# A change to a kernel

A Trainium2 kernel in Tile. Each change is traced through the code before it is run; then its result is given, and at the end why.

## The inputs

From the reference program:

~~~python
D_MODEL = 2048
BATCH = 1
SEQ = 512
DEPTH = 1
PLE_DIM = 256
A_HEADS = 16
A_KV_GROUPS = 4
A_REP = A_HEADS // A_KV_GROUPS
HEAD_DIM = 64
A_WIDTH = A_HEADS * HEAD_DIM
A_KV_WIDTH = A_KV_GROUPS * HEAD_DIM
CMP_LEN = 32
CMP_STRIDE = 16
CMP_RATIO = CMP_LEN // CMP_STRIDE
SEL_BLOCK = 64
SEL_TOP_N = 16
WINDOW = 512
Q_BLOCK = 128
FORCE_BONUS = 1000.0
B_WIDTH = D_MODEL // 2
B_GROUPS = 8
B_GROUP_DIM = B_WIDTH // B_GROUPS
B_CHUNK = 128
N_BRANCHES = 2
NEG = -1e30
EPS = 1e-6
IN_SPLITS = [A_WIDTH,
             6 * A_KV_WIDTH,
             3 * A_HEADS,
             A_WIDTH,
             2 * B_WIDTH,
             B_WIDTH,
             N_BRANCHES * D_MODEL]
IN_WIDTH = int(sum(IN_SPLITS))
SPLIT_IDX = [int(c) for c in np.cumsum(IN_SPLITS)[:-1]]
kernel_name = "hybrid_nsa_gmlp_gated_block"
_drawn_inputs = setup_inputs
def setup_inputs(seed: int = 0) -> dict:
    key = jax.random.key(seed)
    ks = jax.random.split(key, 24)
    f32 = jnp.float32
    nrm = lambda k, shape, sc: jax.random.normal(k, shape, f32) * sc
    L = DEPTH
    return {
        "x": nrm(ks[0], (BATCH, SEQ, D_MODEL), 1.0),
        "p": nrm(ks[1], (DEPTH, BATCH, SEQ, PLE_DIM), 1.0),
        "norm_g": 1.0 + nrm(ks[2], (L, D_MODEL), 0.05),
        "w_in": nrm(ks[3], (L, D_MODEL, IN_WIDTH), D_MODEL ** -0.5),
        "cmp_pe_k": nrm(ks[4], (L, CMP_LEN, HEAD_DIM), 0.1),
        "cmp_w1_k": nrm(ks[5], (L, CMP_LEN, HEAD_DIM, HEAD_DIM), (CMP_LEN * HEAD_DIM) ** -0.5),
        "cmp_w2_k": nrm(ks[6], (L, HEAD_DIM, HEAD_DIM), HEAD_DIM ** -0.5),
        "cmp_pe_v": nrm(ks[7], (L, CMP_LEN, HEAD_DIM), 0.1),
        "cmp_w1_v": nrm(ks[8], (L, CMP_LEN, HEAD_DIM, HEAD_DIM), (CMP_LEN * HEAD_DIM) ** -0.5),
        "cmp_w2_v": nrm(ks[9], (L, HEAD_DIM, HEAD_DIM), HEAD_DIM ** -0.5),
        "ln_v_g": 1.0 + nrm(ks[10], (L, B_WIDTH), 0.05),
        "ln_v_b": nrm(ks[11], (L, B_WIDTH), 0.02),
        "sgu_w": nrm(ks[12], (L, B_GROUPS, B_CHUNK, B_CHUNK), B_CHUNK ** -0.5),
        "sgu_b": 1.0 + nrm(ks[13], (L, B_GROUPS, B_CHUNK), 0.05),
        "w_up_a": nrm(ks[14], (L, A_WIDTH, D_MODEL), A_WIDTH ** -0.5),
        "w_up_b": nrm(ks[15], (L, B_WIDTH, D_MODEL), B_WIDTH ** -0.5),
        "w_out": nrm(ks[16], (L, D_MODEL, D_MODEL), D_MODEL ** -0.5),
        "w_ple": nrm(ks[17], (L, PLE_DIM, D_MODEL), PLE_DIM ** -0.5),
        "w_ple_gate": nrm(ks[18], (L, D_MODEL, D_MODEL), D_MODEL ** -0.5),
        "final_g": 1.0 + nrm(ks[19], (D_MODEL,), 0.05),
    }
def setup_inputs(seed=0):
    import zlib
    import numpy as np
    out = dict(_drawn_inputs(seed))
    spreads = {}
    factors = {'norm_g': 2.693,
     'cmp_pe_k': 8.0,
     'cmp_w1_k': 4.451,
     'cmp_w2_k': 4.421,
     'cmp_pe_v': 21.044,
     'ln_v_g': 8.0,
     'ln_v_b': 33.621,
     'sgu_b': 6.026}
    for name, (base, spread) in spreads.items():
        noise = np.random.default_rng([zlib.crc32(name.encode()), seed]).standard_normal(out[name].shape)
        drawn = base * np.exp(spread * noise) if base else spread * noise
        out[name] = __import__('jax').numpy.asarray(drawn.astype(out[name].dtype))
    for name, factor in factors.items():
        out[name] = (out[name] * factor).astype(out[name].dtype)
    return out
~~~

## The kernel

This version passes the check below. Parts that the changes do not touch are left out, as marked.

~~~python
import math
from collections import deque
from contextlib import ExitStack
from functools import partial
import numpy as np
import concourse.bass as bass
import concourse.tile as tile
from concourse import mybir
from concourse._compat import with_exitstack
from concourse.masks import make_identity
F32 = mybir.dt.float32
F32R = mybir.dt.float32r
# ... lines 13 to 17 left out
P = 128
S = 512
D = 2048
TT = S // P
KT = D // P
HEADS = 16
GROUPS = 4
HD = 64
NCMP = 32
EPS = 1e-6
MASKED = -3.0e32
C_Q, C_KV, C_G, C_ZA, C_UV, C_ZB, C_M = 0, 1024, 2560, 2608, 3632, 5680, 6704
# ... lines 30 to 43 stand in the diff
                      pe_k, w1_k, w2_k, pe_v, w1_v, w2_v, ln_g, ln_b, sgu_w, sgu_b,
                      w_up_a, w_up_b, w_out, w_ple, w_ple_gate, final_g, out):
    nc = tc.nc
    x, out = x[0], out[0]
    p = p[0, 0]
    norm_g, w_in, ln_g, ln_b, sgu_w, sgu_b = norm_g[0], w_in[0], ln_g[0], ln_b[0], sgu_w[0], sgu_b[0]
    pe_k, w1_k, w2_k, pe_v, w1_v, w2_v = pe_k[0], w1_k[0], w2_k[0], pe_v[0], w1_v[0], w2_v[0]
    w_up_a, w_up_b, w_out, w_ple, w_ple_gate = w_up_a[0], w_up_b[0], w_out[0], w_ple[0], w_ple_gate[0]
    ctx.enter_context(tc.manual_schedule())
    const = ctx.enter_context(tc.tile_pool(name="const", bufs=1))
    stream = ctx.enter_context(tc.tile_pool(name="stream", bufs=3))
    acts = ctx.enter_context(tc.tile_pool(name="acts", bufs=1))
    psum = ctx.enter_context(tc.tile_pool(name="psum", bufs=2, space=PSUM))
    def bank(kind, name):
        return psum.tile([P, 512], F32, tag=kind, name=name)
    ident = const.tile([P, P], F32, name="ident")
# ... lines 60 to 70 left out
    ob_h = acts.tile([P, 8, S], F32R, name="ob_h")
    ob_l = acts.tile([P, 8, S], F32R, name="ob_l")
    actp = ctx.enter_context(tc.tile_pool(name="actp", bufs=1, side="right"))
    parts_of = {"h": {}, "l": {}}
    def new_part(i, q, dtype=F32R):
# ... lines 76 to 80 left out
    sums_of = {"5": [ob_h[:, 4 * q:4 * q + 4] for q in range(2)], "6": [ob_l[:, 4 * q:4 * q + 4] for q in range(2)],
               "3": [None, None]}
    def sum_part(p, k, sl):
        if isinstance(k, slice):
            return sums_of[p][k.start // 4][:, k.start % 4:k.start % 4 + k.stop - k.start, sl]
        return sums_of[p][k // 4][:, k % 4, sl]
    def act_h(k, sl=slice(None)):
        return act_part("h", k, sl)
    def act_l(k, sl=slice(None)):
        return act_part("l", k, sl)
# ... lines 91 to 94 left out
    deferred = []
# ... lines 96 to 100 left out
    def high(hi, src, scale=None):
        if scale is None:
            nc.scalar.copy(hi, src)
        else:
            nc.scalar.mul(hi, src, scale)
    def low(hi, lo, src, scale=None):
        if scale is None:
            nc.vector.tensor_tensor(out=lo, in0=src, in1=hi.bitcast(F32), op=ALU.subtract)
        else:
            nc.vector.scalar_tensor_tensor(out=lo, in0=src, scalar=scale, in1=hi.bitcast(F32),
                                           op0=ALU.mult, op1=ALU.subtract)
    def split(hi, lo, src, scale=None, later=False):
        high(hi, src, scale)
        if later:
            deferred.append(lambda: low(hi, lo, src, scale))
        else:
            low(hi, lo, src, scale)
    jobs, subs, loads = [], [], []
    background = deque()
    rings = {"raw": 3, "b11": 4, "b12": 4}
    ring_loads = {tag: [] for tag in rings}
    last_sub, before = [], []
# ... lines 123 to 129 left out
    def weights(job, k, n, c0):
        return job.w[k * P:(k + n) * P, c0:c0 + job.cols].rearrange("(k p) c -> p k c", p=P)
    def add_job(job):
        jobs.append(job)
        if job.kind == "S":
            half, c2 = job.kt // 2, job.c2
            ld = {}
# ... lines 137 to 147 stand in the diff
            return
        first = 0
        while first < job.kt:
            n = min(job.per_load, job.kt - first)
            li = add_load("raw", weights(job, first, n, job.c0), n, job.cols)
            for k in range(first, first + n, job.per_sub):
                last_sub[li] = len(subs)
                subs.append((job, k, min(job.per_sub, first + n - k), (li, first)))
            first += n
    raw, parts = {}, {}
    state = {"loads": 0, "sum": 0, "high": 0, "low": 0, "ahead": 0, "more": 1, "pops": 2, "due": 0}
    def load_to(i):
        while state["loads"] <= min(i, len(loads) - 1):
            tag, src, n, cols = loads[state["loads"]]
            if tag == "raw":
                t = stream.tile([P, n, cols], F32, tag="raw", name="raw")
# ... lines 164 to 176 left out
    quad = {}
    def sum_to(i):
        while state["sum"] <= min(i, len(subs) - 1):
            job, p, j, ld = subs[state["sum"]]
            state["sum"] += 1
            if job.kind != "S" or p not in "5674":
                continue
            b = {tag: raw[ld[tag, j]] for tag in ("b11", "b12") + {"6": ("b22",), "4": ("b21",)}.get(p, ())}
            o, x, y = {"5": ("b12", "b12", "b11"), "6": ("b12", "b22", "b12"),
                       "7": ("b11", "b12", "b11"), "4": ("b12", "b21", "b12")}[p]
            nc.vector.tensor_tensor(out=b[o], in0=b[x], in1=b[y], op=ALU.subtract)
# ... lines 188 to 194 stand in the diff
            h = state["high"]
            job, k, n, ld = subs[h]
            if h > (i if job.kind == "S" else i + more):
                break
            sum_to(h)
            if job.kind == "S":
                hi = quad["pool"].tile([P, 2, job.cols], F32R, tag="hs", name="hs", bufs=3)
            elif k >= job.kt - job.tail:
                hi = f_tiles["tail"]("h", k - job.kt + job.tail)
            else:
                hi = stream.tile([P, n, job.cols], F32R, tag="hi", name="hi", bufs=4)
# ... lines 206 to 210 left out
        while state["low"] <= min(i, len(subs) - 1):
            job, k, n, ld = subs[state["low"]]
# ... lines 213 to 216 left out
                pt[1] = f_tiles["tail"]("l", k - job.kt + job.tail)
            else:
                pt[1] = stream.tile([P, n, job.cols], F32R, tag="lo", name="lo")
# ... lines 220 to 223 left out
    def pop():
        state["due"] += state["pops"]
        while state["due"] >= 1:
            state["due"] -= 1
            if background:
                background.popleft()()
    def gemm():
        si = 0
        for job in jobs:
            if job.kind == "S":
# ... lines 234 to 240 stand in the diff
                    hi, lo, _ = parts.pop(si)
                    si += 1
                    b = BANK_OF[p]
                    if b not in sets:
                        sets[b] = [bank(job.banks[b], f"ps_{job.name}{b}{t}") for t in range(2)]
                    for i in range(2):
                        k = 2 * j + i
                        st, sp = k == 0 and p in "152", k == half - 1
                        for t in range(2):
# ... lines 250 to 252 left out
                            nc.tensor.matmul(o, ah, hi[:, i], start=st, stop=False, skip_group_check=go)
                            nc.tensor.matmul(o, ah, lo[:, i], start=False, stop=False, skip_group_check=go)
                            nc.tensor.matmul(o, al, hi[:, i], start=False, stop=sp, skip_group_check=go)
                            if not (i and t):
# ... lines 257 to 262 stand in the diff
                continue
            if job.kind == "T":
                ps = bank("g", "ps_" + job.name)
            else:
                ps = [bank(b, f"ps_{job.name}{t}") for t, b in enumerate(job.banks)]
            k = 0
            while k < job.kt - job.tail:
                flush()
                split_to(si + state["ahead"] + (k if job.tail else 0), state["more"])
                pop()
                n = subs[si][2]
                hi, lo, _ = parts.pop(si)
                for j in range(n):
                    ah, al = job.act(k)
                    st, sp = k == 0, k == job.kt - 1
# ... lines 278 to 320 left out
    def fill(n):
        for _ in range(n):
            next(run, None)
    def finish(name):
        while name not in done:
            next(run)
        flush()
    ph_ab = ExitStack()
    ph_o = ExitStack()
    mid = o32 = None
    def h_act(k):
        return act_h(k), act_l(k)
    def kk(b, g):
        return g * 2 + b
    def evac_k(b, a):
        def f(ps):
            g0, g1 = kk(b, 2 * a), kk(b, 2 * a + 1)
            lo_r, up_r = slice(0, 64), slice(64, 128)
            for dst, srow, g in ((lo_r, lo_r, g0), (up_r, up_r, g1), (up_r, lo_r, g0), (lo_r, up_r, g1)):
                nc.scalar.copy(ob_h[dst, g], ps[srow])
            for dst, srow, g in ((lo_r, lo_r, g0), (up_r, up_r, g1), (up_r, lo_r, g0), (lo_r, up_r, g1)):
# ... lines 342 to 357 stand in the diff
            for hh in range(2):
                h = 2 * ft + hh
                sc = 0.125 / SLOPE[h]
                q = mid.tile([P, S], F32R, tag="qs", name=f"qs{h}", bufs=6)
                a = slice(64 * hh, 64 * hh + 64)
                b = slice(64 - 64 * hh, 128 - 64 * hh)
                high(q[a], ps[a], sc)
                (later if hh else deferred.append)(lambda q=q, a=a, b=b, sc=sc: low(q[a], q[b], ps[a], sc))
# ... lines 366 to 390 left out
    vs_b, vw_b = ("t", "t", "s", "s"), ("o", "o", "t", "t")
    tok = {}
    def evac_c(which, a):
        def f(ps):
            th, tl = (tok[i][:, :, which] for i in "hl")
            src = ps.rearrange("p (n o e) -> p e o n", n=NCMP, o=8)
            halves = slice(0, 64), slice(64, 128)
            part = [(halves[e], halves[r], 2 * a + r, e) for r in range(2) for e in range(2)]
            for dst, srow, g, e in part:
                nc.scalar.copy(th[dst, :, g, :NCMP], src[srow, e])
            def rest():
                for dst, srow, g, e in part:
                    nc.vector.tensor_tensor(out=tl[dst, :, g, :NCMP], in0=src[srow, e],
                                            in1=th[dst, :, g, :NCMP].bitcast(F32), op=ALU.subtract)
            deferred.append(rest)
        return f
    pl_in, ple_t = {}, {}
    dram = ctx.enter_context(tc.tile_pool(name="dram", bufs=1, space=bass.MemoryType.DRAM))
    spill = dram.tile([S, D], F32, name="spill")
# ... lines 410 to 415 stand in the diff
            o = pl_in["out"][:, cg]
            for t in ((0, 1, 2, 3), (2, 3, 0, 1))[cg % 4 == 2]:
                if "dddd dddd aaaa adad".split()[cg][t] == "a":
# ... lines 419 to 424 left out
    for cg in range(4):
        job = Job(f"pl{cg}", "N", w_ple, 512 * cg, 512, 2, lambda k: (pl_in["h"][:, k], pl_in["l"][:, k]),
                  evac_ple(cg), (xs, ys)[cg % 2])
        if cg == 0:
# ... lines 429 to 449 stand in the diff
        return slice(t * P, t * P + P), slice(c, c + 512)
    def later(f):
        deferred.append(lambda: deferred.append(f))
    def evac_u(c):
        def f(ps):
            for t in range(TT):
                tag, bufs = (("v", 2), ("v", 2), ("g0", 1), ("g1", 1))[t]
# ... lines 457 to 460 left out
    def part_act(p, k, t):
        sl = slice(t * P, t * P + P)
        if p in "124":
            k, sl = k + 8 * (p != "1"), slice(t * P + 256 * (p == "4"), t * P + 256 * (p == "4") + P)
            return act_h(k, sl), act_l(k, sl)
        if p == "7":
            sl = slice(t * P + 256, t * P + 256 + P)
            return act_h(k, sl), act_l(k, sl)
        return sum_part(p, k, sl), sum_part(p, k, slice(t * P + 256, t * P + 256 + P))
    def evac_quad(final, place=None, tiles=True):
        keep = {}
        def e(p, ps):
            if p in "156":
                tag, pool, bufs = {"1": ("s1", quad["pool"], 2), "5": ("hi", stream, 4), "6": ("lo", stream, 3)}[p]
                keep[p] = [pool.tile([P, 512], F32, tag=tag, name="keep" + p, bufs=bufs) for _ in range(2)]
                for t in range(2):
                    nc.scalar.copy(keep[p][t], ps[t])
            elif p in "372":
                other, row, c = {"3": ("6", 0, 512), "7": ("5", 2, 512), "2": ("1", 0, 0)}[p]
                for t in range(2):
                    o = keep[other][t]
                    if place:
                        o = place(row + t, c)
                        nc.vector.tensor_tensor(out=o, in0=ps[t], in1=keep[other][t], op=ALU.add)
                        if final:
                            later(lambda o=o: final(o, o))
                        continue
                    nc.vector.tensor_tensor(out=o, in0=ps[t], in1=o, op=ALU.add)
                    later(lambda o=o, t=t: final(row + t, c, o, o))
            else:
                for t in range(2):
                    if place:
                        (final or nc.scalar.copy)(place(2 + t, 0), ps[t])
                        continue
                    final(2 + t, 0, stream.tile([P, 512], F32, tag="hi", name="c21", bufs=4) if tiles else None, ps[t])
        return e
# ... lines 497 to 504 left out
        nc.scalar.activation(g, src, AF.Tanh, scale=0.5)
# ... lines 506 to 581 left out
        sl = x2_tiles[cg][:, t]
# ... lines 583 to 589 left out
        nc.scalar.activation(o, src, AF.Tanh, scale=0.5)
# ... lines 591 to 596 left out
        sl = ple_add(cg, t, sg_tiles[cg][:, t])
        deferred.append(lambda: nc.scalar.activation(sg_tiles[cg][:, t], sl, AF.Square, accum_out=ss[:, t, cg:cg + 1]))
    def final_weigh(cg, t):
        sl = x2_tiles[cg][:, t]
        nc.vector.tensor_tensor(out=sl, in0=sl, in1=f_tiles["fg"][:, 512 * cg:512 * cg + 512], op=ALU.mult)
    waiting = [lambda: final_weigh(2, TT - 1)]
    def evac_last(ps, t):
# ... lines 604 to 610 left out
        sg = stream.tile([P, 512], F32, tag="hi", name="sg", bufs=4)
        nc.scalar.activation(sg, ps[t], AF.Tanh, scale=0.5)
        nc.scalar.activation(warm, eps_t, AF.Sqrt)
        sl = ple_add(3, t, sg)
        nc.scalar.activation(sg, sl, AF.Square, accum_out=ss[:, t, 3:4])
        last = t == TT - 1
# ... lines 617 to 623 left out
        def put(cg):
            c = slice(512 * cg, 512 * cg + 512)
            rows, o = out[t * P:t * P + P, c], x2_tiles[cg][:, t]
# ... lines 627 to 641 left out
        if not last:
            nc.scalar.activation(warm, eps_t, AF.Tanh)
    def gate_act(p, k, t):
        if p != "7":
            return part_act(p, k, t)
        sl = slice(t * P, t * P + P)
        return tuple(s3x[k // 4][:, k % 4, slice(sl.start + o, sl.stop + o)] for o in (0, 256))
    s3x = []
# ... lines 650 to 655 stand in the diff
        pl_in["out"] = xin.tile([P, 4, TT, 512], F32, name="ple", bufs=1)
        p_nat = xin.tile([P, TT, 256], F32, name="p_nat", bufs=1)
        pl_in["h"], pl_in["l"] = ob_h[:, 0:2], ob_l[:, 0:2]
        sq = ob_h[:, 4:8].rearrange("p f t -> p (f t)")
        g_row = xin.tile([KT, P], F32, name="g_row", bufs=1)
        g_col = xin.tile([P, KT], F32, name="g_col", bufs=1)
        st = xin.tile([P, TT, 2], F32, name="st", bufs=1)
# ... lines 663 to 677 left out
        def scale(t):
            nc.vector.reciprocal(st[:, t, 0:1], st[:, t, 1:2])
            nc.vector.tensor_scalar(out=xt[t], in0=xt[t], scalar1=st[:, t, 0:1], scalar2=None, op0=ALU.mult)
        banks = {}
# ... lines 682 to 722 left out
        for k in range(4, KT, 2):
# ... lines 724 to 728 left out
            turned(k + 1)
            fill(2)
        state["more"] = 1
# ... lines 732 to 745 stand in the diff
    nc.gpsimd.iota(b0, pattern=[[1, S]], base=-384, channel_multiplier=-1, allow_small_or_imprecise_dtypes=True)
    nc.gpsimd.affine_select(out=b0, in_=b0, pattern=[[-1, S]], compare_op=ALU.is_ge, fill=MASKED,
                            base=384, channel_multiplier=1)
    nc.gpsimd.iota(c0, pattern=[[-P, TT], [16, NCMP]], base=31, channel_multiplier=-1,
                   allow_small_or_imprecise_dtypes=True)
    nc.gpsimd.affine_select(out=c0, in_=c0, pattern=[[P, TT], [-16, NCMP]], compare_op=ALU.is_ge, fill=MASKED,
                            base=-31, channel_multiplier=1)
    nc.gpsimd.memset(cm, 1.0)
    nc.gpsimd.affine_select(out=cm, in_=cm, pattern=[[-16, NCMP]], compare_op=ALU.is_ge, fill=0.0,
                            base=-31, channel_multiplier=1)
    with tc.tile_pool(name="cmp", bufs=1) as cmp:
        w1t, pet = {}, {}
        for i in "hl":
            tok[i] = cmp.tile([P, 8, 2, GROUPS, NCMP + 2], F32R, name="tok" + i)
            nc.gpsimd.memset(tok[i].bitcast(F32)[:, :, :, :, NCMP:], 0.0)
            w1t[i] = cmp.tile([P, 16, 2, HD], F32R, name="w1" + i)
        w2t = o32[:, 4, 256:384].rearrange("p (i e) -> p i e", i=2)
        for n, pe in enumerate((pe_k, pe_v)):
            pet[n] = cmp.tile([NCMP, 2, HD], F32, name=f"pe{n}")
            for i in range(2):
                nc.gpsimd.dma_start(pet[n][:, i], pe)
        w1r = [o32[:, 2 * n:2 * n + 2].rearrange("p a (m e) -> p (a m) e", e=HD) for n in range(2)]
        for n, w1 in enumerate((w1_k, w1_v)):
            nc.gpsimd.dma_start(w1r[n], w1.rearrange("l d e -> (l d) e").rearrange("(m p) e -> p m e", p=P))
# ... lines 770 to 776 stand in the diff
            src = b[:, :NCMP].rearrange("p (s o e) -> p e o s", s=2, o=8)
            for e, rows in enumerate((slice(0, 64), slice(64, 128))):
                h, l = (tok[i][rows, :, n, 0, NCMP:] for i in "hl")
                nc.vector.tensor_copy(h, src[rows, e])
# ... lines 781 to 790 stand in the diff
            th, tl = (tok[i][:, m % 8].rearrange("p s g n -> p (s g n)") for i in "hl")
            wh, wl = (w1t[i][:, m].rearrange("p s e -> p (s e)") for i in "hl")
            nc.tensor.matmul(o, wh, th, start=st, stop=False)
            nc.tensor.matmul(o, wh, tl, start=False, stop=False)
            nc.tensor.matmul(o, wl, th, start=False, stop=sp)
            if m == 7:
                nc.scalar.copy(o32[:, 6, :8 * (NCMP + 2)], o)
            if m % 4 == 3:
                fill(1)
# ... lines 800 to 804 left out
        for n, rows in enumerate((lo_r, up_r)):
# ... lines 806 to 810 left out
        nc.scalar.activation(t, y, AF.Tanh, scale=0.5)
        nc.vector.scalar_tensor_tensor(out=y, in0=t, scalar=1.0, in1=y, op0=ALU.add, op1=ALU.mult)
        for r in range(4):
            nc.vector.tensor_scalar(out=h[:, :, r], in0=y, scalar1=0.5, scalar2=None, op0=ALU.mult)
        fill(8)
        b = bank("o", "ps_kc")
        nc.tensor.matmul(b[:, :128], w2t[lo_r].rearrange("e i f -> e (i f)"), h[lo_r, :, 0], start=True, stop=True)
        split(kc_h, kc_l, b[:, :128].rearrange("p (g n) -> p g n", g=GROUPS))
        b = bank("o", "ps_vc")
        for g in range(GROUPS):
# ... lines 821 to 827 stand in the diff
    kcp = att.tile([P, 2, 224], F32R, name="kcp")
    vcb = att.tile([P, 2, P], F32, name="vcb")
    nc.gpsimd.memset(kcp.bitcast(F32), 0.0)
    nc.gpsimd.memset(vcb, 0.0)
    slots = []
# ... lines 833 to 835 left out
    def scores(s):
# ... lines 837 to 840 left out
        st = att.tile([P, 2, 2, 2], F32, tag="st", name="st", bufs=6)
# ... lines 842 to 864 left out
    def weigh(s):
        ft, i, br = slots[s]
        n, nb = (i + 1) * P, len(br)
        pts, st = prob[s]
# ... lines 869 to 875 left out
    def blocks(s):
# ... lines 877 to 880 left out
        for j in range(len(br)):
            ks = list(range(i + 1))
# ... lines 883 to 886 left out
    def transpose_probs(s, bi):
# ... lines 888 to 897 left out
        hi = att.tile([P, S], F32R, tag="pth", name="pth", bufs=3)
        lo = att.tile([P, S], F32R, tag="ptl", name="ptl", bufs=3)
        split(hi[:, :w], lo[:, :w], b[:, :w], later=True)
        moved[s, bi] = (hi, lo)
    def values(s, bi):
# ... lines 903 to 905 left out
        hi, lo = moved.pop((s, bi))
# ... lines 907 to 909 left out
        for e, (j, k) in enumerate(bl[bi]):
            w = vt[:, br[j], k, g]
            first = br[j] == 0 and bi == 0 and e == 0
            last = br[j] == 1 and bi == len(bl) - 1 and e == len(bl[bi]) - 1
# ... lines 914 to 926 left out
        def add():
            nc.vector.tensor_tensor(out=t[0:64], in0=t[0:64], in1=o[0:64, :, 0], op=ALU.add)
            nc.vector.tensor_tensor(out=t[64:128], in0=t[64:128], in1=o[64:128, :, 1], op=ALU.add)
            nc.gpsimd.tensor_tensor(out=tf, in0=tf, in1=oc_t[ft][:, 256 * hf:256 * hf + 256], op=ALU.add)
            if gated:
                nc.gpsimd.tensor_tensor(out=dst, in0=dst, in1=tf, op=ALU.mult)
# ... lines 933 to 948 left out
    def cmp_softmax(g):
# ... lines 950 to 953 left out
        st = att.tile([P, 2, TT, 4], F32, tag="cst", name="cst", bufs=2)
# ... lines 955 to 966 left out
    def cmp_weigh(g):
        c, st = pct_t["c"]
# ... lines 969 to 998 left out
    for s in range(n + 3):
# ... lines 1000 to 1018 left out
        share = per_period / sum(e[0] not in off_pe for e in events)
        for e in events:
            if e[0] not in off_pe:
                flush()
            e[0](*e[1:])
            if e[0] not in off_pe:
# ... lines 1025 to 1030 stand in the diff
    ph_q = ExitStack()
    quad["pool"] = ph_q.enter_context(tc.tile_pool(name="quad", bufs=1))
    ph_mix = ExitStack()
    mix["pool"] = ph_mix.enter_context(tc.tile_pool(name="mix", bufs=1))
    def oa_chunk(c):
        f1, f2 = o32[:, c], o32[:, c + 4]
        lo_t, hi_t = slice(0, 256), slice(256, 512)
        w = {}
        def put(src, i, n):
            o = quad["pool"].tile([P, 2, S], F32R, tag="hs", name="oa", bufs=3)[:, :, :256 * n]
            split(o[:, 0], o[:, 1], src, 0.5, later=True)
            def store():
                for j in range(n):
                    nc.gpsimd.dma_start(oa_dram[:, i + j, :, c], o[:, :, 256 * j:256 * j + 256])
            deferred.append(store)
        def sums(i, j, x, y, z, op):
            nc.vector.tensor_tensor(out=w["t"][:, i], in0=x, in1=y, op=op)
            nc.vector.tensor_tensor(out=w["t"][:, j], in0=z[0], in1=z[1], op=ALU.subtract)
        def sums_12():
            t = w["t"] = quad["pool"].tile([P, 4, 256], F32, tag="ls", name="oas", bufs=3)
            sums(0, 1, f1[:, hi_t], f2[:, hi_t], (t[:, 0], f1[:, lo_t]), ALU.add)
        def sums_43():
            t = w["t"]
            sums(2, 3, f2[:, lo_t], t[:, 1], (f1[:, lo_t], f1[:, hi_t]), ALU.subtract)
        def pair(i):
# ... lines 1056 to 1125 stand in the diff
    bn = new_sum().rearrange("p a s -> p (a s)")[:8, :P]
    for hf in range(2):
        nc.sync.dma_start(wn[hf], sgu_w[4 * hf:4 * hf + 4].rearrange("g t s -> t g s"))
    nc.sync.dma_start(bn, sgu_b)
    nc.gpsimd.memset(tri, 1.0)
    nc.gpsimd.affine_select(out=tri, in_=tri, pattern=[[1, P]], compare_op=ALU.is_ge, fill=0.0,
                            base=0, channel_multiplier=-1)
    fill(16)
# ... lines 1134 to 1137 left out
    for hf in range(2):
# ... lines 1139 to 1144 left out
        fill(4)
    while background:
        fill(1)
    for _ in range(4):
        flush()
    ph_o.close()
    s4p = ctx.enter_context(tc.tile_pool(name="s4p", bufs=1, side="right"))
    def new_s4(q, dtype=F32R):
# ... lines 1153 to 1167 stand in the diff
    def aggregate():
        for t in range(TT):
# ... lines 1170 to 1172 left out
    def ln_rows(c):
        for tag, src in (("g0", ln_g), ("g1", ln_b)):
# ... lines 1175 to 1181 left out
        nc.vector.scalar_tensor_tensor(out=v, in0=v, scalar=mv[:, t, 0:1], in1=ln["g0"], op0=ALU.subtract, op1=ALU.mult)
        nc.vector.scalar_tensor_tensor(out=v, in0=v, scalar=sd[:, t:t + 1], in1=ln["g1"], op0=ALU.mult, op1=ALU.add)
# ... lines 1184 to 1186 left out
    def group(g):
        w = {}
        cols = slice(g * P, g * P + P)
# ... lines 1190 to 1192 left out
        def first():
            grab("v", vl_dram, "v", 2)
            grab("u", u_dram, "g0", 1)
            w["w"] = mix["pool"].tile([P, P], F32, tag="w", name="mix_w")
            nc.gpsimd.dma_start(w["w"], ws_dram[:, g])
        def second():
            grab("z", zb_dram, "g1", 1)
# ... lines 1200 to 1208 left out
        def turn():
# ... lines 1210 to 1212 left out
            def store():
                h, l = (mix["pool"].tile([P, S], F32R, tag="v", name="ob" + n, bufs=2) for n in "hl")
                split(h, l, b, 0.5)
                for i, o in enumerate((h, l)):
                    nc.gpsimd.dma_start(ob_dram[:, i, g], o)
# ... lines 1218 to 1221 left out
        background.append(lambda c=c: ln_rows(c))
# ... lines 1223 to 1249 left out
    def new_x(dtype=F32):
# ... lines 1251 to 1268 left out
        background.extend(lambda t=t: gate_a(cg, t) for t in range(TT))
    def turn_merged(cg, banks, n):
        for j in (0, 2):
            pair = [bank(banks[i], "ps_m") for i in range(2)]
# ... lines 1273 to 1303 left out
    def turn_x2(cg, banks, dest, n, third=None):
# ... lines 1305 to 1320 left out
            def store():
                for i, t in enumerate((hi, lo)):
                    nc.gpsimd.dma_start(s3x_dram[:, i, k], t)
# ... lines 1324 to 1331 left out
        st = quad["pool"].tile([P, 2, S], F32R, tag="ls", name="stage", bufs=3)
# ... lines 1333 to 1367 left out
        k1, k2 = slice(2 * c, 2 * c + 2), slice(2 * c + 8, 2 * c + 10)
        w = {}
        def s1():
            o = w["1"] = new_sum()
            add(o, act_h(k1, hi_t), act_h(k2, hi_t))
            add(o, o, act_l(k1, hi_t))
            add(o, o, act_l(k2, hi_t))
            parts_later(sum_part("5", k1, lo_t), sum_part("5", k1, hi_t), o, lambda: w.update(ready=True))
# ... lines 1376 to 1380 left out
        def s4():
            assert w["ready"]
            o = w["1"]
            sub(o, act_h(k2, lo_t), w["2"])
            add(o, o, act_l(k2, lo_t))
            parts_later(sum_part("3", k1, lo_t), sum_part("3", k1, hi_t), o)
# ... lines 1387 to 1399 left out
    new_sum = partial(stream.tile, [P, 2, 256], F32, tag="lo", name="sum", bufs=3)
# ... lines 1401 to 1420 left out
    background.extend(lambda t=t: final_add(0, t) for t in range(TT))
# ... lines 1422 to 1427 left out
    f_tiles["tail"] = lambda i, k: tails[i][:, k:k + 1]
# ... lines 1429 to 1440 left out
    background.extend(lambda t=t: final_add(2, t) for t in range(TT))
    background.extend([nothing, load_last])
    background.extend(lambda t=t: final_add(1, t) for t in range(TT))
    background.extend([nothing, nothing, load_tiles])
    background.extend(lambda cg=cg: final_weigh(cg, TT - 1) for cg in range(2))
# ... lines 1446 to 1458 left out
    for i, (shape, dtype) in enumerate(_OUTS):
# ... lines 1460 to 1465 left out
~~~

## The check

Each version is built for the chip and then run in the instruction-level simulator with its race detector on. The run must end, and the outputs must be finite and agree with the reference within bounds. A version can fail by a data race, a semaphore race, a deadlock, NaN or inf, wrong values, a read of memory that it has not written, or a refusal by the build. The simulator fills memory that was never written with NaN and refuses most reads of bytes that still belong to an earlier tile. Tile gives a tile its slot at its first write; tiles of one tag take their slots in the order in which the code first writes them, while other ready work may be reordered; a deadlock over slots is found when the kernel is built.

## Change 1, to the kernel above

~~~diff
--- before.py
+++ after.py
@@ -30,14 +30,16 @@
 SLOPE = [float(v) for v in np.power(
     np.float32(2.0), -8.0 * np.arange(1, HEADS + 1, dtype=np.float32) / HEADS).astype(np.float32)]
 class Job:
-    def __init__(self, name, kind, w, c0, cols, kt, act, evac, banks=None, tail=0, c2=None):
+    def __init__(self, name, kind, w, c0, cols, kt, act, evac, banks=None, tail=0, c2=None,
+                 pairs=("15", "63", "7", "24"), after=None):
         self.name, self.kind, self.w, self.c0, self.cols, self.kt = name, kind, w, c0, cols, kt
+        self.pairs, self.after = pairs, after
         self.act, self.evac, self.banks, self.tail = act, evac, banks, tail
         self.c2 = c0 + cols if c2 is None else c2
         self.per_sub = max(1, 512 // cols)
         self.per_load = 2 * self.per_sub
-def products(kt):
-    return [(p, j) for pair in ("15", "63", "7", "24") for j in range(kt // 4) for p in pair]
+def products(job):
+    return [(p, j) for pair in job.pairs for j in range(job.kt // 4) for p in pair]
 BANK_OF = {"1": 0, "6": 0, "7": 0, "4": 0, "5": 1, "3": 1, "2": 2}
 @with_exitstack
 def kernel_body(ctx: ExitStack, tc: tile.TileContext, x, p, norm_g, w_in,
@@ -137,11 +139,13 @@
             for j in range(half // 2):
                 for tag, c in (("b11", job.c0), ("b12", c2)):
                     ld[tag, j] = add_load(tag, weights(job, 2 * j, 2, c), 2, job.cols)
-            for tag, c in (("b22", c2), ("b21", job.c0)):
+            twice = "6" in job.pairs
+            for tag, c in (("b22", c2),) + twice * (("b22a", c2),) + (("b21", job.c0),):
                 for j in range(half // 2):
                     ld[tag, j] = add_load("raw", weights(job, half + 2 * j, 2, c), 2, job.cols)
-            for p, j in products(job.kt):
-                last = {"7": ("b11",), "4": ("b12", "b21"), "3": ("b22",)}.get(p, ())
+            for p, j in products(job):
+                last = {"7": ("b11",), "4": ("b12", "b21"), "3": ("b22a" if twice else "b22",),
+                        "6": twice * ("b22",)}.get(p, ())
                 for tag in last:
                     last_sub[ld[tag, j]] = len(subs)
                 subs.append((job, p, j, ld))
@@ -188,7 +192,8 @@
     def source(i):
         job, k, n, ld = subs[i]
         if job.kind == "S":
-            return raw[ld[{"1": "b11", "5": "b12", "6": "b12", "3": "b22", "7": "b11", "2": "b21", "4": "b12"}[k], n]]
+            b22 = "b22a" if "6" in job.pairs else "b22"
+            return raw[ld[{"1": "b11", "5": "b12", "6": "b12", "3": b22, "7": "b11", "2": "b21", "4": "b12"}[k], n]]
         return raw[ld[0]][:, k - ld[1]:k - ld[1] + n]
     def split_to(i, more=1):
         while state["high"] < len(subs):
@@ -234,7 +239,7 @@
                 sets = {}
                 quad["spare"] = {"o": "g", "g": "o"}[job.banks[0]]
                 half = job.kt // 2
-                for p, j in products(job.kt):
+                for p, j in products(job):
                     flush()
                     split_to(si + state["ahead"])
                     pop()
@@ -257,6 +262,8 @@
                                 yield
                     if k == half - 1:
                         job.evac(p, sets[b])
+                    if job.after:
+                        job.after(p, j)
                     if p == "4" and k == half - 1:
                         done.add(job.name)
                     yield
@@ -342,16 +349,46 @@
                 nc.vector.tensor_tensor(out=ob_l[dst, g], in0=ps[srow], in1=ob_h[srow, g].bitcast(F32),
                                         op=ALU.subtract)
         return f
-    def evac_v(b):
+    def evac_kw(a):
         def f(ps):
-            for t in range(TT):
-                src = ps[t][:, :256].rearrange("p (g d) -> p g d", g=GROUPS)
-                split(vt[:, b, t, :, 0:HD], vt[:, b, t, :, HD:], src)
-                if b == 1:
-                    nc.scalar.activation(gates[:, t], ps[t][:, 256:304], AF.Tanh, scale=0.5)
-                    nc.vector.tensor_scalar(out=gates[:, t], in0=gates[:, t], scalar1=1.0, scalar2=0.5,
-                                            op0=ALU.add, op1=ALU.mult)
+            h, l = (stream.tile([P, S], F32R, tag=tag, name="kw" + tag, bufs=n) for tag, n in (("hi", 4), ("lo", 3)))
+            split(h, l, ps)
+            for i, o in enumerate((h, l)):
+                nc.gpsimd.dma_start(kw_dram[:, a, i], o)
         return f
+    def evac_vw(ps):
+        for t in (2, 3, 0, 1):
+            o = stream.tile([P, GROUPS, 2 * HD], F32R, tag="hi", name="vw", bufs=4)
+            split(o[:, :, 0:HD], o[:, :, HD:], ps[t][:, :256].rearrange("p (g d) -> p g d", g=GROUPS))
+            nc.scalar.activation(o32[:, 0, 48 * t:48 * t + 48], ps[t][:, 256:304], AF.Tanh, scale=0.5)
+            nc.gpsimd.dma_start(vw_dram[:, t], o)
+        g = o32[:, 0, 0:192]
+        nc.vector.tensor_scalar(out=g, in0=g, scalar1=1.0, scalar2=0.5, op0=ALU.add, op1=ALU.mult)
+        nc.gpsimd.dma_start(gates_dram, g)
+    def place_kv(t, c):
+        return o32[:, t + (4 if c else 0)]
+    kv_evac = []
+    def evac_kv(p, ps):
+        if not kv_evac:
+            kv_evac.append(evac_quad(None, place_kv))
+        kv_evac[0](p, ps)
+    def kv_act(p, k, t):
+        if p in "124":
+            return part_act(p, k, t)
+        b, sl = ob_h if p in "53" else ob_l, slice(t * P, t * P + P)
+        return b[:, k, sl], b[:, k, slice(sl.start + 256, sl.stop + 256)]
+    def after_kv(p, j):
+        ks = slice(2 * j, 2 * j + 2)
+        if p in "56":
+            nc.gpsimd.dma_start((ob_h if p == "5" else ob_l)[:, ks], sum_dram[{"5": "3", "6": "7"}[p]][:, ks])
+        if p in "37" and j == 3:
+            load_kw(0 if p == "3" else 1)
+    def load_kw(i):
+        for a in range(2):
+            g0, g1 = kk(1, 2 * a), kk(1, 2 * a + 1)
+            for rows in (slice(0, 64), slice(64, 128)):
+                for src, g in ((slice(0, 64), g0), (slice(64, 128), g1)):
+                    nc.gpsimd.dma_start((ob_h, ob_l)[i][rows, g], kw_dram[src, a, i])
     qs = {}
     def evac_q(ft):
         def f(ps):
@@ -410,6 +447,10 @@
     oa_dram = dram.tile([P, 7, 2, 4, 256], F32R, name="oa_d")
     ob_dram = dram.tile([P, 2, 8, S], F32R, name="ob_d")
     s3_dram = dram.tile([P, 2, 8, 256], F32R, name="s3_d")
+    sum_dram = {q: dram.tile([P, 8, S], F32R, name=f"sum{q}_d") for q in "5637"}
+    kw_dram = dram.tile([P, 2, 2, S], F32R, name="kw_d")
+    gates_dram = dram.tile([P, TT * 48], F32, name="gates_d")
+    vw_dram = dram.tile([P, TT, GROUPS, 2 * HD], F32R, name="vw_d")
     ws_dram = dram.tile([P, 8, P], F32, name="ws_d")
     def evac_ple(cg):
         def f(ps):
@@ -429,21 +470,17 @@
             job.per_load = 1
         add_job(job)
     for a in range(2):
-        add_job(Job(f"kc{a}", "T", w_in, C_KV + 128 * a, 128, KT, h_act, evac_c(0, a)))
-    for a in range(2):
-        add_job(Job(f"vc{a}", "T", w_in, C_KV + 256 + 128 * a, 128, KT, h_act, evac_c(1, a)))
-    for b, c in ((0, 512), (1, 1024)):
-        for a in range(2):
-            add_job(Job(f"k{b}{a}", "T", w_in, C_KV + c + 128 * a, 128, KT, h_act, evac_k(b, a)))
-    add_job(Job("vs", "N", w_in, C_KV + 768, 256, KT, h_act, evac_v(0), vs_b))
-    add_job(Job("vw", "N", w_in, C_KV + 1280, 304, KT, h_act, evac_v(1), vw_b))
+        add_job(Job(f"kw{a}", "T", w_in, C_KV + 1024 + 128 * a, 128, KT, h_act, evac_kw(a)))
+    add_job(Job("vw", "N", w_in, C_KV + 1280, 304, KT, h_act, evac_vw, ("s", "s", "g", "g")))
+    add_job(Job("kv", "S", w_in, C_KV + 512, 512, KT, kv_act, evac_kv,
+                ("o", "t", "s"), c2=C_KV, pairs=("15", "6", "3", "7", "24"), after=after_kv))
     def q_job(ft):
         add_job(Job(f"q{ft}", "T", w_in, C_Q + 128 * ft, 128, KT, h_act, evac_q(ft)))
     def z_job(ft):
         add_job(Job(f"za{ft}", "T", w_in, C_ZA + 128 * ft, 128, KT, h_act, evac_za(ft)))
-    for s in "q0 q1 z0 q2 q3 z1 q4 q5 z2 q6 q7 z3 z4 z5 z6 z7".split():
+    for s in "q0 q1 z0 z1 q2 q3 z2 q4 q5 z3 q6 q7 z4 z5 z6 z7".split():
         (q_job if s[0] == "q" else z_job)(int(s[1]))
-    phase_b_units = 16 * 14
+    phase_b_units = 16 * 13
     u_dram, vn_dram, vl_dram, zb_dram = (dram.tile([S, 1024], F32, name=n) for n in ("u_d", "vn_d", "vl_d", "zb_d"))
     mix = {}
     def block(t, c):
@@ -650,6 +687,95 @@
     add_job(Job("pg0", "N", w_ple_gate, 0, 512, KT, h_act, evac_first, zs))
     add_job(Job("pg1", "S", w_ple_gate, 512, 512, KT, gate_act, evac_quad(final_sg, place_sg), ("o", "s", "t")))
     add_job(Job("pg3", "N", w_ple_gate, 1536, 512, KT, h_act, evac_last, ("s", "s", "g", "g"), tail=8))
+    lo_t, hi_t = slice(0, 256), slice(256, 512)
+    def sub(o, x, y, op=ALU.subtract):
+        x, y = (i.bitcast(F32) if i.dtype == F32R else i for i in (x, y))
+        nc.vector.tensor_tensor(out=o, in0=x, in1=y, op=op)
+    def add(o, x, y):
+        sub(o, x, y, ALU.add)
+    def parts_later(hi, lo, src, then=None):
+        def second():
+            low(hi, lo, src)
+            if then:
+                then()
+        def first():
+            high(hi, src)
+            deferred.append(second)
+        deferred.append(first)
+    def new_sum():
+        return quad["pool"].tile([P, 2, 256], F32, tag="s1", name="sum", bufs=2)
+    def sum_chunk(c, fourth=True):
+        k1, k2 = slice(2 * c, 2 * c + 2), slice(2 * c + 8, 2 * c + 10)
+        w = {}
+        def whole():
+            t = w["t"] = quad["pool"].tile([P, 4, 256], F32, tag="ls", name="whole", bufs=3)
+            add(t[:, 0:2], act_h(k1, hi_t), act_l(k1, hi_t))
+            add(t[:, 2:4], act_h(k1, lo_t), act_l(k1, lo_t))
+        def s1():
+            o = w["1"] = new_sum()
+            add(o, w["t"][:, 0:2], act_h(k2, hi_t))
+            add(o, o, act_l(k2, hi_t))
+            parts_later(sum_part("5", k1, lo_t), sum_part("5", k1, hi_t), o, lambda: w.update(ready=True))
+        def s23():
+            o, t = new_sum(), w["t"]
+            w["2"] = o
+            sub(o, w["1"], t[:, 2:4])
+            sub(t[:, 2:4], t[:, 2:4], t[:, 0:2])
+            parts_later(sum_part("6", k1, lo_t), sum_part("6", k1, hi_t), o)
+            st = quad["pool"].tile([P, 2, S], F32R, tag="ls", name="stage", bufs=3)
+            def store():
+                for i, t in enumerate((lo_t, hi_t)):
+                    nc.gpsimd.dma_start(s3_dram[:, i, k1], st[:, :, t])
+            parts_later(st[:, :, lo_t], st[:, :, hi_t], t[:, 2:4], store)
+        def s4():
+            assert w["ready"]
+            o = w["1"]
+            sub(o, act_h(k2, lo_t), w["2"])
+            add(o, o, act_l(k2, lo_t))
+            parts_later(sum_part("3", k1, lo_t), sum_part("3", k1, hi_t), o)
+        return [whole, s1, s23] + fourth * [s4]
+    def s4_chunk(c, new_sum=new_sum):
+        k1, k2 = slice(2 * c, 2 * c + 2), slice(2 * c + 8, 2 * c + 10)
+        w = {}
+        def first():
+            o = w["o"] = new_sum()
+            sub(o, act_h(k2, lo_t), sum_part("6", k1, lo_t))
+            sub(o, o, sum_part("6", k1, hi_t))
+        def second():
+            o = w["o"]
+            add(o, o, act_l(k2, lo_t))
+            parts_later(sum_part("3", k1, lo_t), sum_part("3", k1, hi_t), o)
+        return [first, second]
+    def early_chunk(c):
+        k1, k2 = slice(2 * c, 2 * c + 2), slice(2 * c + 8, 2 * c + 10)
+        w = {}
+        def keep(q, t):
+            return lambda: nc.gpsimd.dma_start(sum_dram[q][:, k1], t)
+        def staged(q, src):
+            st = quad["pool"].tile([P, 2, S], F32R, tag="ls", name="stage", bufs=3)
+            parts_later(st[:, :, lo_t], st[:, :, hi_t], src, keep(q, st))
+        def whole():
+            t = w["t"] = quad["pool"].tile([P, 4, 256], F32, tag="ls", name="whole", bufs=3)
+            add(t[:, 0:2], act_h(k1, hi_t), act_l(k1, hi_t))
+            add(t[:, 2:4], act_h(k1, lo_t), act_l(k1, lo_t))
+        def s1():
+            o = w["1"] = new_sum()
+            add(o, w["t"][:, 0:2], act_h(k2, hi_t))
+            add(o, o, act_l(k2, hi_t))
+            parts_later(ob_h[:, k1, lo_t], ob_h[:, k1, hi_t], o, keep("5", ob_h[:, k1]))
+        def s23():
+            o, t = new_sum(), w["t"]
+            w["2"] = o
+            sub(o, w["1"], t[:, 2:4])
+            sub(t[:, 2:4], t[:, 2:4], t[:, 0:2])
+            parts_later(ob_l[:, k1, lo_t], ob_l[:, k1, hi_t], o, keep("6", ob_l[:, k1]))
+            staged("7", t[:, 2:4])
+        def s4():
+            o = w["1"]
+            sub(o, act_h(k2, lo_t), w["2"])
+            add(o, o, act_l(k2, lo_t))
+            staged("3", o)
+        return [whole, s1, s23, s4]
     run = gemm()
     with tc.tile_pool(name="xin", bufs=4, side="right") as xin:
         xt = [xin.tile([P, D], F32, tag="xt", name=f"xt{t}") for t in range(TT)]
@@ -732,14 +858,41 @@
         state["ahead"] = 2
         fill(3)
         split_to(13)
+    orow = ph_o.enter_context(tc.tile_pool(name="orow", bufs=1, side="right"))
+    o32 = orow.tile([P, 8, S], F32, name="o32")
+    ph_kv = ExitStack()
+    quad["pool"] = ph_kv.enter_context(tc.tile_pool(name="quad0", bufs=1))
+    for c in range(4):
+        background.extend(early_chunk(c))
+    state["pops"] = 1
+    finish("kw1")
+    state["pops"] = 0.5
+    finish("vw")
+    state["pops"] = 1
+    finish("kv")
+    assert not background
+    ph_kv.close()
+    del quad["pool"]
     mid = ph_ab.enter_context(tc.tile_pool(name="mid", bufs=1))
     vt = mid.tile([P, 2, TT, GROUPS, 2 * HD], F32R, name="vt")
     gates = mid.tile([P, TT, 48], F32, name="gates")
+    nc.gpsimd.dma_start(vt[:, 1], vw_dram)
+    nc.gpsimd.dma_start(gates.rearrange("p t h -> p (t h)"), gates_dram)
     kc_h = mid.tile([P, GROUPS, NCMP], F32R, name="kc_h")
     kc_l = mid.tile([P, GROUPS, NCMP], F32R, name="kc_l")
     vc = mid.tile([P, GROUPS, HD], F32, name="vc")
-    orow = ph_o.enter_context(tc.tile_pool(name="orow", bufs=1, side="right"))
-    o32 = orow.tile([P, 8, S], F32, name="o32")
+    def turn_kv(c, kind):
+        b = bank(kind, "ps_kv")
+        for t in range(TT):
+            nc.tensor.transpose(b[:, t * P:t * P + P], o32[:, 4 * (c < 512) + t, c % 512:c % 512 + P], ident)
+        return b
+    turned_c = [turn_kv(P * i, "ttss"[i]) for i in range(4)]
+    fill(1)
+    turned_k = [turn_kv(512 + P * i, "o") for i in range(2)]
+    for a, b in enumerate(turned_k):
+        evac_k(0, a)(b)
+    for t in range(TT):
+        split(vt[:, 0, t, :, 0:HD], vt[:, 0, t, :, HD:], o32[:, t, 256:].rearrange("p (g d) -> p g d", g=GROUPS))
     b0 = mid.tile([P, S], F32, name="b0")
     c0 = mid.tile([P, TT, NCMP], F32, name="c0")
     cm = mid.tile([P, NCMP], F32, name="cm")
@@ -770,7 +923,10 @@
         for n, w2 in enumerate((w2_k, w2_v)):
             for i in range(2):
                 nc.gpsimd.dma_start(w2t[64 * n:64 * n + 64, i], w2)
-        finish("vc0")
+        for i, b in enumerate(turned_c):
+            evac_c(i // 2, i % 2)(b)
+        fill(12)
+        state["pops"] = 2
         for n in range(2):
             b = bank("t", "ps_pe")
             nc.tensor.transpose(b[:, :NCMP], pet[n].rearrange("l i d -> l (i d)"), ident[:NCMP, :NCMP])
@@ -781,10 +937,9 @@
                 nc.vector.tensor_tensor(out=l, in0=src[rows, e], in1=h.bitcast(F32), op=ALU.subtract)
             for c in (slice(0, 8), slice(8, 16)):
                 background.append(lambda n=n, c=c: split(w1t["h"][:, c, n], w1t["l"][:, c, n], w1r[n][:, c]))
-        finish("vc1")
         while background:
             fill(1)
-        fill(9)
+        fill(4)
         hid = [bank("o", f"ps_hid{i}")[:, :8 * (NCMP + 2)] for i in range(2)]
         for m in range(16):
             o, st, sp = hid[m // 8], m % 8 == 0, m % 8 == 7
@@ -821,7 +976,7 @@
             nc.tensor.matmul(b[:, g * HD:g * HD + HD], h[up_r, g].rearrange("e r n -> e (r n)"), w2t[up_r, 0],
                              start=True, stop=True)
         nc.vector.tensor_copy(vc, b[:, :256].rearrange("p (g d) -> p g d", g=GROUPS))
-        finish("q1")
+        finish("za0")
     ph_b = ph_ab.enter_context(ExitStack())
     att = ph_b.enter_context(tc.tile_pool(name="att", bufs=1))
     tmp_pool.update(p=att, n=1)
@@ -1025,6 +1180,8 @@
                 credit += share
                 fill(int(credit))
                 credit -= int(credit)
+    for q, t in (("5", ob_h), ("6", ob_l)):
+        nc.gpsimd.dma_start(t, sum_dram[q])
     finish("za7")
     flush()
     ph_ab.close()
@@ -1056,70 +1213,9 @@
             return w["t"][:, i:i + 2].rearrange("p o t -> p (o t)")
         return [sums_12, lambda: put(pair(0), 1, 2), sums_43, lambda: put(pair(2), 3, 2),
                 lambda: put(f2, 5, 2), lambda: put(f1[:, lo_t], 0, 1)]
-    lo_t, hi_t = slice(0, 256), slice(256, 512)
-    def sub(o, x, y, op=ALU.subtract):
-        x, y = (i.bitcast(F32) if i.dtype == F32R else i for i in (x, y))
-        nc.vector.tensor_tensor(out=o, in0=x, in1=y, op=op)
-    def add(o, x, y):
-        sub(o, x, y, ALU.add)
-    def parts_later(hi, lo, src, then=None):
-        def second():
-            low(hi, lo, src)
-            if then:
-                then()
-        def first():
-            high(hi, src)
-            deferred.append(second)
-        deferred.append(first)
-    def new_sum():
-        return quad["pool"].tile([P, 2, 256], F32, tag="s1", name="sum", bufs=2)
-    def sum_chunk(c, fourth=True):
-        k1, k2 = slice(2 * c, 2 * c + 2), slice(2 * c + 8, 2 * c + 10)
-        w = {}
-        def whole():
-            t = w["t"] = quad["pool"].tile([P, 4, 256], F32, tag="ls", name="whole", bufs=3)
-            add(t[:, 0:2], act_h(k1, hi_t), act_l(k1, hi_t))
-            add(t[:, 2:4], act_h(k1, lo_t), act_l(k1, lo_t))
-        def s1():
-            o = w["1"] = new_sum()
-            add(o, w["t"][:, 0:2], act_h(k2, hi_t))
-            add(o, o, act_l(k2, hi_t))
-            parts_later(sum_part("5", k1, lo_t), sum_part("5", k1, hi_t), o, lambda: w.update(ready=True))
-        def s23():
-            o, t = new_sum(), w["t"]
-            w["2"] = o
-            sub(o, w["1"], t[:, 2:4])
-            sub(t[:, 2:4], t[:, 2:4], t[:, 0:2])
-            parts_later(sum_part("6", k1, lo_t), sum_part("6", k1, hi_t), o)
-            st = quad["pool"].tile([P, 2, S], F32R, tag="ls", name="stage", bufs=3)
-            def store():
-                for i, t in enumerate((lo_t, hi_t)):
-                    nc.gpsimd.dma_start(s3_dram[:, i, k1], st[:, :, t])
-            parts_later(st[:, :, lo_t], st[:, :, hi_t], t[:, 2:4], store)
-        def s4():
-            assert w["ready"]
-            o = w["1"]
-            sub(o, act_h(k2, lo_t), w["2"])
-            add(o, o, act_l(k2, lo_t))
-            parts_later(sum_part("3", k1, lo_t), sum_part("3", k1, hi_t), o)
-        return [whole, s1, s23] + fourth * [s4]
-    def s4_chunk(c, new_sum=new_sum):
-        k1, k2 = slice(2 * c, 2 * c + 2), slice(2 * c + 8, 2 * c + 10)
-        w = {}
-        def first():
-            o = w["o"] = new_sum()
-            sub(o, act_h(k2, lo_t), sum_part("6", k1, lo_t))
-            sub(o, o, sum_part("6", k1, hi_t))
-        def second():
-            o = w["o"]
-            add(o, o, act_l(k2, lo_t))
-            parts_later(sum_part("3", k1, lo_t), sum_part("3", k1, hi_t), o)
-        return [first, second]
     oa_items = [f for c in range(4) for f in oa_chunk(c)]
-    sum_items = [f for c in range(4) for f in sum_chunk(c, False)]
-    for i in range(12):
-        background.extend(oa_items[2 * i:2 * i + 2] + sum_items[i:i + 1])
-    state["pops"] = 1.6
+    background.extend(oa_items)
+    state["pops"] = 1
     wn, ws = ([mix["pool"].tile([P, 4, P], F32, tag=tags[i], name=n, bufs=2 if tags == "vv" else 1) for i in range(2)]
               for n, tags in (("wn", "vv"), ("ws", ("g0", "g1"))))
     tri = mix["pool"].tile([P, P], F32, tag="w", name="tri")
@@ -1153,15 +1249,17 @@
         t = s4p.tile([P, 4, S], dtype, tag=f"s4{q}", name=f"s4{q}")
         return t
     sums_of["3"] = [new_s4(q) for q in range(2)]
-    for c in range(4):
-        background.extend(s4_chunk(c))
-    state["pops"] = 1.2
+    for q in range(2):
+        nc.gpsimd.dma_start(sums_of["3"][q], sum_dram["3"][:, 4 * q:4 * q + 4])
+    state["pops"] = 1
     finish("u1")
+    for q in range(2):
+        for a, t in ((act_h, lo_t), (act_l, hi_t)):
+            nc.gpsimd.dma_start(a(slice(4 * q, 4 * q + 4), hi_t), sum_dram["7"][:, 4 * q:4 * q + 4, t])
     def load_s3():
         for q in range(2):
             for i, a in enumerate((act_h, act_l)):
                 nc.gpsimd.dma_start(a(slice(4 * q, 4 * q + 4), slice(256, 512)), s3_dram[:, i, 4 * q:4 * q + 4])
-    load_s3()
     finish("zb")
     assert not background
     ln = {}
~~~

### Trace

1. Hunks in order.
 - `Job`/`products`: adds `pairs` and `after`.
 - `add_job`/`source`: a second load set `b22a` on tag `raw` (ring 3) when "6" stands alone.
 - `gemm`: calls `job.after(p, j)`.
 - `evac_kw`, `evac_vw`, `kv_act`, `after_kv`, `load_kw`: stream tags `hi` (4) and `lo` (3), `o32`, `ob_h`, `ob_l`, new DRAM tiles.
 - Job list: kc, vc, ks, vs become one S job `kv`; kw and vw run before it; the z order moves.
 - Helpers move up; `early_chunk` is new.
 - After `xin`: `orow` opens early, a temporary pool `quad0` opens (`hs`, `ls`, `s1`, `b11`, `b12`), then `mid`, reloads, and `turn_kv` on banks t, t, s, s, o, o.
 - cmp phase: waits replaced, `finish("za0")`.
 - After attention: `ob_h`/`ob_l` reloaded; `sum_items` removed.
 - After `ph_o`: `sums_of["3"]` and sum "7" come from DRAM; one `load_s3()` removed.

2. Weight loads. For `kv`, `"6" in job.pairs` is true; for default jobs the tuple holds "63", so it is false and `False * (...)` is empty. Raw loads run b22 j=0..3, b22a j=0..3, b21 j=0..3. Consumption is 6 j=0..3, 3 j=0..3, then 24, the same order. `last_sub` for b22 is sub 6,j; for b22a it is 3,j. `sum_to` reads `b22` for "6" and `source` reads `b22a` for "3". Each name is loaded before its reader, and ring 3 is drained in order.

3. Weight recurrences and PSUM. Does splitting "63" disturb the in-place chain? b12 becomes b12-b11 at 5, b22-b12 at 6, and 7 takes b12-b11 after 6. Sub 3 does not change b12, so the chain holds. Banks: 1, 6, 7, 4 accumulate in set 0, 5 and 3 in set 1, 2 in set 2, with `start` only for "152". Evac 6 still precedes evac 3, which needs `keep["6"]`.

4. Activation sums. `early_chunk` gives 5 = A12+A22, 6 = 5-A11, 7 = A11-A12, 3 = A21-6, with high at tokens 0:256 and low at 256:512. `kv_act` reads 5 and 3 from `ob_h` and 6 and 7 from `ob_l`, at `sl` and `sl+256`. Layouts agree. `after_kv("5", j)` puts sum 3 over pair j just after its last "5" read; "6" likewise puts sum 7 in `ob_l`.

5. Are the sums written in code order before their reads? There are 16 items. pl0..3 give subs 0..7, kw0 8..11, kw1 12..15. `split_to(13)` fits a generator near sub 11 or 12, which leaves 4 or 5 pops in kw1; the exact fill counts are left out. vw has 16 subs at 0.5, so 8 pops. With 12 done, chunk 3 is popped at kv steps 1..4. Its s1 is at step 2, high at flush 3, low at flush 4; product (5,3) is step 8. Sum 3's store is queued at flush 6, and its load comes after step 8. This closes for the likely count.

6. Tag `s1` (2 slots) is shared by the sums and `keep["1"]`, which takes both at step 7, (1,3). Can keep wait on a tile whose reader is issued later? Chunk 3's `w["1"]` is last read by `staged("3")`: s4 at step 4, high at flush 5, low at flush 6. All precede step 7. Fewer than 3 pops in kw1 would break this; the printed `split_to(13)` speaks against so few.

7. Tag `ls` (3 slots): weight lows plus `whole` and two stages. At kv step 1 the lows of kv1..kv3 fill it, and `whole` waits for kv1's matmul, whose operands are already issued. At step 4 stage 7 waits for kv4, (5,1), whose `ob_h` pair 1 is long done; kv6's low waits for kv5, (1,2). At flush 5 the low of stage 7 frees `whole` before stage 3 is first written. No wait points to a later instruction on the same engine.

8. Stream tags. At a kw evac, hi of si+1..si+3 may be live, so the kw tile takes the freed slot of si; the next high, si+4, waits for si+1's matmul or the kw store, both already able to run. At vw's end the next subs are S and use `hs`, so the four vw tiles only wait on vw's own subs and earlier stores. `keep["5"]` takes two `hi` until evac 7, `keep["6"]` two `lo` until evac 3; q0's prefetch starts near the end of "24". The `place` branch never takes `c21`.

9. Placement. c0 = C_KV+512 lands in `o32[:, 0:4]`, c2 = C_KV in `o32[:, 4:8]`. `turn_kv` uses `4 * (c < 512) + t`: c=0..384 gives kc0, kc1, vc0, vc1, matching `evac_c(i // 2, i % 2)`; 512 and 640 give the selected keys; `o32[:, t, 256:]` is vs at +768. Gates sit briefly in `o32[:, 0, 0:192]` and are stored before `place_kv` reuses the row. All eight rows are covered by products 3, 7, 2 and 4.

10. Window keys. `evac_k` puts the lower rows of a pair into g0 on both halves and the upper rows into g1. `load_kw` does the same by DMA for odd g (1, 3, 5, 7), after the last "3" or "7" read; `evac_k(0, a)` fills even g. Every `ob_h`/`ob_l` row is written before attention. `vt[:, 1]` gets [P, 4, 4, 128] and gates get 192 columns; shapes match.

11. Legality. DMA sides are SBUF and DRAM, dtypes equal on both; by the Trainium skill's DMA: Bandwidth & Descriptors page a float32r destination always casts, which only GpSimd may do, and all the new float32r DMAs are issued from `nc.gpsimd`. That page also says two DMAs are unordered without a completion wait; DRAM stores then loads (`sum_dram`, `kw_dram`) are pool tiles, whose accesses Tile tracks and waits on. No new GpSimd operand is in PSUM.

12. cmp phase. `w1r` reuses `o32[:, 0:4]`, and its DMA is written after the vs splits and transposes that read the rows. turned_c holds both t and both s banks, turned_k both o; only `fill(1)` intervenes, and q0 uses tag g. `evac_c` runs before `bank("t", "ps_pe")`, and its deferred reads go in the following fills.

13. Does `finish("za0")` run an evacuation before its pool exists? `tmp_pool.update(p=att, n=1)` comes afterwards; the initial `tmp_pool` and `evac_za` are left out, so this stays open. An `update` suggests an earlier value. If za0 lands in `o32[:, 0]`, `w1r` was split by `while background: fill(1)`, with q0 and q1 ahead of za0. `16 * 13` agrees with q0, q1, z0 done out of 16.

14. Late phase. `ob_h`/`ob_l` get sums 5 and 6 after attention, `sums_of["3"]` gets sum 3, and after u1 `act_h`/`act_l` 256:512 get the high and low of sum 7, just as `part_act("7")` reads them. `w["ready"]` was only asserted, in `sum_chunk` and `x2_chunk`. The kept `load_s3` serves later `s3_dram` contents from `sum_chunk`, defined before use.

15. Space. `quad0` is 12+12+4 KiB for `hs`, `ls` and `s1`, plus 16+16 for `b11` and `b12`, and closes before `mid` opens; the full total cannot be formed.

16. Weighing. No printed line gives a certain fault. The riskiest new access is `keep["1"]` on `s1` against chunk 3's sums; `state["pops"] = 1` during kw1 with `split_to(13)` closes it for the likely count. The open points are the unseen `tmp_pool` start and the exact number of units run before `finish("kw1")`; either would show as a build failure. The forecast is a pass.

Verdict before the run: it passes the check (chance of passing: 71 in 100).

### Result

The version passed the check. It also gave the right result on a Trainium2 chip.

## Why change 1 passed

A near version deadlocked:

~~~text
DeadlockException: Deadlock detected!
Tile raw_2416 (needed by I-2417, InstDMACopy from kernel.py::170) is waiting for a slot of tag 'raw' (without tag= or offset=, a tile's tag is its name) of pool 'stream' (bufs=3); all of that tag's slots are held by raw_2135, raw_2198, raw_2286.
Tile qs6_2331 (needed by I-2332, InstActivation from kernel.py::107) is waiting for a slot of tag 'qs' of pool 'mid' (bufs=6); all of that tag's slots are held by qs0_1807, qs1_1809, qs2_1952, qs3_1954, qs4_2149, qs5_2151.
Tile ps_t_2401 (needed by I-2402, InstMatmult from kernel.py::1051) is waiting for a slot of tag 't' of pool 'psum' (bufs=2); all of that tag's slots are held by ps_t_2336, ps_t_2378.
[cut]
~~~

From that version to this one:

~~~diff
--- before.py
+++ after.py
@@ -479,5 +479,5 @@
     def z_job(ft):
         add_job(Job(f"za{ft}", "T", w_in, C_ZA + 128 * ft, 128, KT, h_act, evac_za(ft)))
-    for s in "q0 q1 z0 q2 q3 z1 q4 q5 z2 q6 q7 z3 z4 z5 z6 z7".split():
+    for s in "q0 q1 z0 z1 q2 q3 z2 q4 q5 z3 q6 q7 z4 z5 z6 z7".split():
         (q_job if s[0] == "q" else z_job)(int(s[1]))
     phase_b_units = 16 * 13
~~~

The risk was the query tiles: tag `qs` has `bufs=6` and each q job fills two, so q0 to q2 take all six and `qs6`, from q3, needs a slot that attention has released. The code decides how far attention has got when q3 is issued, because the jobs are filled between attention's events. Before the change attention began after `finish("q1")`, with z0, q2, q3 next: q3 was third. Change 1 starts it after `finish("za0")`. With the old order q3 would then be second, one job of 4 subs earlier; the new order leaves z1, q2, q3, so q3 is third again, and `16 * 13` covers the 13 remaining jobs.

The near version kept the old order. Its message shows `qs6` waiting while `qs0` to `qs5` hold all six slots, a matmul waiting for a `t` bank, and a weight load waiting on `raw`. The likely cycle, as the message is cut and names only holders: the activation for `qs6` waits for score matmuls not yet issued, the later evacuations on that engine queue behind it, so `t` is not freed and the matmuls stall. The job order is the only differing line: z1, z2 and z3 move ahead of q2, q4 and q6, and of these only z1 comes before q3.

The trace in hindsight. The forecast was right, but its reasons missed the real risk. Step 13 counted "q0, q1, z0 done out of 16" correctly, 16 - 3 = 13, but went no further: it did not ask where q3 then falls against the six `qs` slots. Step 16 ranked `keep["1"]` on `s1` riskiest, while the near version broke on `qs`. Steps 5 and 6 rested on an inferred number of pops in kw1, and step 13 on the left-out `tmp_pool` and `evac_za`; the pass settles that these do not fail the build or the run here. The exact rate of filling during attention is also in left-out lines.

To carry over. When a change moves the point at which attention starts in a job list, recount how many jobs precede the first one that reuses a slot of a bounded tag (here `qs`, six slots, q3), and compare that with the passing order.
